# A change to a kernel

A Trainium2 kernel in raw Bass. Each change is traced through the code before it is run; then its result is given, and at the end why.

## The inputs

From the reference program:

~~~python
D_MODEL = 2048
BATCH = 1
SEQ = 512
DEPTH = 1
CHUNK = 64
D_MIX = D_MODEL
SB_HEADS = 8
SB_HEAD_DIM = 128
D_SB = SB_HEADS * SB_HEAD_DIM
POOL_WINDOWS = (2, 4, 8, 16)
POOL_GROUPS = len(POOL_WINDOWS)
D_POOL = D_MIX - D_SB
POOL_GROUP = D_POOL // POOL_GROUPS
D_IN = 4 * D_SB + 2 * D_POOL
Q_BLOCK = 128
EPS = 1e-6
kernel_name = "hybrid_stickbreak_pool_block"
_drawn_inputs = setup_inputs
def setup_inputs(seed: int = 0) -> dict:
    key = jax.random.key(seed)
    ks = jax.random.split(key, 8)
    x = jax.random.normal(ks[0], (BATCH, SEQ, D_MODEL), jnp.float32)
    pre_norm_gain = 1.0 + 0.05 * jax.random.normal(ks[1], (DEPTH, D_MODEL), jnp.float32)
    w_in = jax.random.normal(ks[2], (DEPTH, D_MODEL, D_IN), jnp.float32) * D_MODEL ** -0.5
    w_pool = jax.random.normal(ks[3], (DEPTH, POOL_GROUPS, POOL_GROUP, POOL_GROUP), jnp.float32) * POOL_GROUP ** -0.5
    pool_scale = 1.0 + 0.1 * jax.random.normal(ks[4], (DEPTH, D_POOL), jnp.float32)
    w_out = jax.random.normal(ks[5], (DEPTH, D_MIX, D_MODEL), jnp.float32) * D_MIX ** -0.5
    post_norm_gain = 1.0 + 0.05 * jax.random.normal(ks[6], (DEPTH, D_MODEL), jnp.float32)
    return {"x": x, "pre_norm_gain": pre_norm_gain, "w_in": w_in, "w_pool": w_pool,
            "pool_scale": pool_scale, "w_out": w_out, "post_norm_gain": post_norm_gain}
def setup_inputs(seed=0):
    import zlib
    import numpy as np
    out = dict(_drawn_inputs(seed))
    spreads = {}
    factors = {}
    for name, (base, spread) in spreads.items():
        noise = np.random.default_rng([zlib.crc32(name.encode()), seed]).standard_normal(out[name].shape)
        drawn = base * np.exp(spread * noise) if base else spread * noise
        out[name] = __import__('jax').numpy.asarray(drawn.astype(out[name].dtype))
    for name, factor in factors.items():
        out[name] = (out[name] * factor).astype(out[name].dtype)
    return out
~~~

## The kernel

This version passes the check below. Parts that the changes do not touch are left out, as marked.

~~~python
from contextlib import ExitStack
import concourse.bass as bass
from concourse import mybir
F32 = mybir.dt.float32
F32R = mybir.dt.float32r
ACT = mybir.ActivationFunctionType
ALU = mybir.AluOpType
AX_X = mybir.AxisListType.X
P = 128
BANK = 512
SEQ = 512
D = 2048
KT = D // P
# ... lines 14 to 19 left out
TT = SEQ // P
# ... lines 21 to 25 left out
OUT_CHUNKS = (D // BANK) * KK
SCALE = float(HD) ** -0.5
EPS = 1e-6
# ... lines 29 to 62 left out
LATE_OF = {kind: t for t, kind in enumerate(LATE)}
LAST = LATE_OF[5, 0]
SPLIT_ORDER = list(range(LAST - PAIRS)) + [t for q in range(PAIRS) for t in (LAST - PAIRS + q, LAST + q)]
SPLIT_AT = {t: n for n, t in enumerate(SPLIT_ORDER)}
FORM = 2 * PAIRS
ROW_ORDER = (2, 3, 0, 1)
TAIL_ROWS = (0, 1)
# ... lines 70 to 95 left out
def hybrid_layer(nc, xT, x, pre_gain, w_v, w_heads, w_pool, pool_scale, w_out, post_gain, out):
    with ExitStack() as ctx:
        def sb(name, shape, dt=F32, scope=ctx):
            return scope.enter_context(nc.sbuf_tensor(name, shape, dt))
        def sem(name):
            return ctx.enter_context(nc.semaphore(name))
        with ExitStack() as early:
            fill = sb("fill", [P, P], scope=early)
        with ExitStack() as early:
            sb("x_rows_pad", [P, 5 * OPERAND], scope=early)
            x_rows = sb("x_rows", [P, TT * D], scope=early)
# ... lines 107 to 128 left out
        out_ss = sb("out_ss", [P, TT * 4])
        out_ms = sb("out_ms", [P, TT])
# ... lines 131 to 143 left out
        with ExitStack() as outs:
            post_gain_rows = sb("post_gain_rows", [P, D], scope=outs)
# ... lines 146 to 186 left out
        ps = ctx.enter_context(nc.psum_tensor("ps", [P, 8 * BANK], F32))
# ... lines 188 to 196 left out
        def rows_bank(dc, s):
            return bank((ACC if dc % 2 == 0 else 0) + s)
# ... lines 199 to 220 left out
        v_rows_done = sem("v_rows_done")
        v_drained = sem("v_drained")
        squared = sem("squared")
        ms_ready = sem("ms_ready")
        rstd_ready = sem("rstd_ready")
        rstd_turned = sem("rstd_turned")
        rstd_spread = sem("rstd_spread")
        hn_done = sem("hn_done")
        a_summed = sem("a_summed")
        a_hi_done = sem("a_hi_done")
        a_split = sem("a_split")
        pool_const = sem("pool_const")
        vec_const = sem("vec_const")
        copied = sem("copied")
        combined = sem("combined")
        folded = sem("folded")
        qk_hi_done = sem("qk_hi_done")
        qk_ready = sem("qk_ready")
        scores_done = sem("scores_done")
        z_abs = sem("z_abs")
        z_exp = sem("z_exp")
        z_ln = sem("z_ln")
        softplus_done = sem("softplus_done")
        softplus_masked = sem("softplus_masked")
        softplus_hi = sem("softplus_hi")
        softplus_ready = sem("softplus_ready")
        later_summed = sem("later_summed")
        later_hi_done = sem("later_hi_done")
        later_ready = sem("later_ready")
        v_hi_done = sem("v_hi_done")
        v_ready = sem("v_ready")
        wp_hi_done = sem("wp_hi_done")
        wp_ready = sem("wp_ready")
        logits_done = sem("logits_done")
        weights_exp = sem("weights_exp")
        weights_masked = sem("weights_masked")
        weights_hi = sem("weights_hi")
        weights_ready = sem("weights_ready")
        y_done = sem("y_done")
        y_free = sem("y_free")
        gate_abs = sem("gate_abs")
        gate_exp = sem("gate_exp")
        gate_ln = sem("gate_ln")
        gate_logsig = sem("gate_logsig")
        gate_sig = sem("gate_sig")
        gate_done = sem("gate_done")
        u_summed = sem("u_summed")
        u_window = sem("u_window")
        u_fixed = sem("u_fixed")
        u_mixed = sem("u_mixed")
        mixed_hi_done = sem("mixed_hi_done")
        mixed_ready = sem("mixed_ready")
        pool_done = sem("pool_done")
        pool_free = sem("pool_free")
        mix_hi_done = sem("mix_hi_done")
        mix_split = sem("mix_split")
        o_hi_done = sem("o_hi_done")
        o_split = sem("o_split")
        o_chunk_done = sem("o_chunk_done")
        rows_done = sem("rows_done")
        rows_free = sem("rows_free")
# ... lines 282 to 287 stand in the diff
        s_hi_done = sem("s_hi_done")
        s_split = sem("s_split")
        s3_hi_done = sem("s3_hi_done")
        s3_split = sem("s3_split")
        late_hi_done = sem("late_hi_done")
        late_split = sem("late_split")
        late_done = sem("late_done")
        late_summed = sem("late_summed")
        late_t1 = [sem(f"late_t1_{q}") for q in range(PAIRS)]
        late_t3 = [sem(f"late_t3_{q}") for q in range(PAIRS)]
        kept = sem("kept")
        joined = sem("joined")
        c11_done = sem("c11_done")
        tail_loaded = [sem(f"tail_loaded{s}") for s in TAIL_ROWS]
        POOL_CONSTS = 4
        def turned_part(q):
            return sum1[q * QUADRANT:(q + 1) * QUADRANT, 0:P].rearrange("p (s t) -> p s t", s=TT)
# ... lines 305 to 314 stand in the diff
        def rows_tile_of(s, dc):
            return rows_part(s, dc * BANK, (dc + 1) * BANK)
        def ss_at(s, dc):
            return 4 * s + (0, 1, 3, 2)[dc]
        FORM_TILES = ((2, 2), (2, 3), (3, 2), (3, 3), (0, 3), (1, 3), (0, 2), (1, 2))
        def rows_count(s, dc):
            return TT * dc + s + 1 if dc < 2 else 2 * TT + FORM_TILES.index((s, dc)) + 1
        def late_raw(t, lo=False):
            slot = late_slot(t)
            if slot < RAW_SLOTS:
                return raw_slot(raw_lo if lo else raw, slot)
            if slot < RAW_SLOTS + 2:
                return raw_slot(raw_more_lo if lo else raw_more, slot - RAW_SLOTS)
            return (raw_last_lo if lo else raw_last)[:, :]
        def out_weights_of(dc, q):
            a = q % 2 * QUARTER
            return w_out[KK * dc + q // 2][:, a:a + QUARTER]
        def tail_rows(s, a, b):
            return x_rows[:, s * D + a:s * D + b]
        def late_base(t):
            kind, q = LATE[t]
            if kind == "plain":
                return out_weights_of(1, q)
            return out_weights_of(2 if kind in (0, 1, 5, 6) else 3, q if kind in (0, 1, 4) else PAIRS + q)
        OP_AT = {1: 4, 2: 5, 3: 6}
        def s_operand(lo, op, q):
            a = OP_AT[op] * OPERAND + 2 * q * SEQ
            return a_ops[:, a:a + 2 * SEQ].rearrange(
                "p (k t) -> p k t", k=2)[:, :, lo * HALF:(lo + 1) * HALF]
        def s3_operand(lo, q):
            a = 4 * q * SEQ
            return a_ops[:, a:a + 4 * SEQ].rearrange(
                "p (k t) -> p k t", k=2)[:, :, lo * SEQ + HALF:(lo + 1) * SEQ]
        def mix_pair(q, half, tok):
            k = half * KH + 2 * q
            return mix[:, k * SEQ:(k + 2) * SEQ].rearrange(
                "p (k t) -> p k t", k=2)[:, :, tok * HALF:(tok + 1) * HALF]
        def sum_pair(t):
            return t[:, :].rearrange("p (k t) -> p k t", k=2)
        def mix_tile(k):
            return mix[:, k * SEQ:(k + 1) * SEQ]
        def raw_slot(t, slot):
            return t[:, slot * QUARTER:(slot + 1) * QUARTER]
        def hi_slot(g):
            return w_hi[:, g % HI_SLOTS * QUARTER:(g % HI_SLOTS + 1) * QUARTER]
        def late_hi(t):
            if t < LAST:
                return hi_slot(t)
            a = OP_AT[1] * OPERAND + (t - LAST) * QUARTER
            return a_ops[:, a:a + QUARTER]
        def step_slot(g):
            if g < V_STEPS:
                return g % RAW_SLOTS
            return ROLE[(g - V_STEPS) // PRODUCTS][(g - V_STEPS) % PRODUCTS]
        def out_weights(lo, slot):
            if slot == OUT_SLOTS - 1:
                return (o_lo3 if lo else o_hi3)[:, :]
            a = (4 + slot) * OPERAND + lo * CHUNK
            return a_ops[:, a:a + CHUNK]
        def mix_part(k, lo):
            a = (2 * k + lo) * SEQ
# ... lines 376 to 400 left out
        def _(sp):
# ... lines 402 to 404 left out
            def load_x_rows(s):
                sp.dma_start(x_rows[:, s * D:(s + 1) * D], x[s]).then_inc(x_rows_loaded[s], 16)
# ... lines 407 to 491 left out
            for t in range(LATE_SLOTS, LATE_STEPS + 4):
                sp.wait_ge(late_done, t - LATE_SLOTS + 1)
                load_late(t)
                if t == LATE_STEPS - 1:
                    sp.wait_ge(late_done, LATE_OF[2, PAIRS - 1] + 1)
                    for s in TAIL_ROWS:
                        sp.dma_start(tail_rows(s, 0, D), x[s]).then_inc(tail_loaded[s], 16)
# ... lines 499 to 506 left out
        def _(act):
            act.dma_start(pre_gain_col[:, :], pre_gain).then_inc(gain_loaded, 16)
            act.preload_act_table_set("natural_log_exp_and_others")
            def x_hi_of(i):
# ... lines 511 to 514 left out
                act.activation(x_hi[i % X_SLOTS][:, :], mix_tile(k), ACT.Copy,
                               scale=pre_gain_col[:, k:k + 1]).then_inc(x_hi_done, 1)
# ... lines 517 to 532 left out
            def square_of(s):
                rows = x_rows[:, s * D:(s + 1) * D]
# ... lines 535 to 559 left out
            def v_drain(g, s):
# ... lines 561 to 567 left out
                act.activation(dst, bank(V_BANK[g][s]).rearrange("p (h d) -> p h d", h=KC), ACT.Copy,
                               scale=rstd_col[:, s:s + 1]).then_inc(v_drained, 1)
# ... lines 570 to 611 left out
            def copy_out(u, p):
# ... lines 613 to 619 left out
                elif p == 1:
                    if u > 0:
                        act.wait_ge(folded, 3 * u)
                    act.activation(p1_neg[:, :], src, ACT.Copy, scale=-1.0).then_inc(copied, 1)
                elif p == 2:
                    if r in (2, 4):
                        act.wait_ge(u_mixed, h + 1)
                    act.activation(p2_copy(u), src, ACT.Copy, scale=-1.0).then_inc(copied, 1)
# ... lines 628 to 634 left out
            def q_hi_of(h, u):
                act.wait_ge(combined, 4 * u + 4)
                act.activation(q_hi[:, :], q_raw[:, :], ACT.Copy, scale=SCALE).then_inc(qk_hi_done, 1)
            def softplus_exp(h):
# ... lines 639 to 641 left out
                act.activation(tri[:, :], tri[:, :], ACT.Exp, scale=-1.0).then_inc(z_exp, 1)
            def softplus_ln(h):
                act.wait_ge(z_exp, h + 1)
                act.activation(tri[:, :], tri[:, :], ACT.Ln, bias=1.0).then_inc(z_ln, 1)
# ... lines 646 to 667 left out
            def gate_softplus(h, which):
# ... lines 669 to 679 left out
                act.activation(gate_work[:, :], gate_work[:, :], ACT.Exp, scale=-1.0).then_inc(gate_exp, 1)
                act.wait_ge(gate_exp, n + 1)
                act.activation(gate_work[:, :], gate_work[:, :], ACT.Ln, bias=1.0).then_inc(gate_ln, 1)
# ... lines 683 to 847 left out
            def rows_square(s, dc):
                n = rows_count(s, dc)
                if dc == 0:
                    act.wait_ge(*((rows_done, s + 1) if s < TT - 1 else (o_chunk_done, KK)))
                    src = rows_bank(dc, s)
                elif dc == 1:
                    act.wait_ge(*((rows_done, TT + s) if s < TT - 1 else (late_done, FORM)))
                    src = rows_bank(dc, s)
                elif (s, dc) in ((0, 2), (1, 2)):
                    act.wait_ge(c11_done, s + 1)
                    src = form_bank(5, s)
                elif (s, dc) in ((0, 3), (1, 3)):
                    act.wait_ge(late_done, LATE_OF[3, PAIRS - 1] + 1)
                    src = form_bank(3, s)
                else:
                    act.wait_ge(joined, 6 + FORM_TILES.index((s, dc)) + 1)
                    src = rows_tile_of(s, dc)
                if n > 1:
                    act.wait_ge(rows_squared, n - 1)
                at = ss_at(s, dc)
                junk = work[:, :]
                if (s, dc) == (0, 3):
                    act.activation(junk, src, ACT.Square, scale=not_first[:, 0:1],
                                   accum_out=out_ss[:, at:at + 1]).then_inc(rows_squared, 1)
                else:
                    act.activation(junk, src, ACT.Square,
                                   accum_out=out_ss[:, at:at + 1]).then_inc(rows_squared, 1)
            def keep_of(p, i):
                if p == 0:
                    act.wait_ge(late_done, LATE_OF[p, PAIRS - 1] + 1)
                else:
                    act.wait_ge(joined, 2 + i + 1)
                act.wait_ge(s3_split, PAIRS)
                if p == 0:
                    act.activation(rows_tile_of(i, 3), form_bank(0, i), ACT.Copy).then_inc(kept, 1)
                else:
                    act.activation(rows_tile_of(2 + i, 3), form_bank(1, i), ACT.Copy,
                                   scale=-1.0).then_inc(kept, 1)
            for q in range(PAIRS):
                s_hi_of(q, 1)
                s_hi_of(q, 2)
            for q in range(PAIRS):
                s_hi_of(q, 3)
                if q < 2:
                    late_hi_of(q)
            for t in range(LAST - 2):
                late_hi_of(t + 2)
                if t + 2 >= LAST - PAIRS:
                    late_hi_of(t + 2 + PAIRS)
                if t == 0:
                    for s in range(TT):
                        rows_square(s, 0)
                if PAIRS <= t < 2 * PAIRS:
                    s3_hi_of(t - PAIRS)
                if t == FORM:
                    for s in range(TT):
                        rows_square(s, 1)
                if t == LATE_OF[0, PAIRS - 1] + 1:
                    keep_of(0, 0)
                    keep_of(0, 1)
                if t == LATE_OF[6, PAIRS - 1] + 1:
                    keep_of(1, 0)
                    keep_of(1, 1)
# ... lines 911 to 918 stand in the diff
            dve.memset(ones_col[:, :], 1.0).then_inc(vec_const, 1)
            dve.memset(not_first[:, :], 1.0).then_inc(vec_const, 1)
            dve.wait_ge(vec_const, 3)
            dve.memset(not_first[0:1, :], 0.0).then_inc(vec_const, 1)
            dve.memset(neg_not_first[:, :], -1.0).then_inc(vec_const, 1)
            dve.wait_ge(vec_const, 5)
            dve.memset(neg_not_first[0:1, :], 0.0).then_inc(vec_const, 1)
            VEC = 6
            def x_lo_of(i):
                k = V_ORDER[i]
                dve.wait_ge(x_hi_done, i + 1)
                dve.scalar_tensor_tensor(x_lo[i % X_SLOTS][:, :], mix_tile(k), pre_gain_col[:, k:k + 1],
                                         x_hi[i % X_SLOTS][:, :].bitcast(F32),
                                         ALU.mult, ALU.subtract).then_inc(x_split, 1)
            def w_lo_of(g):
                dve.wait_ge(w_hi_done, g + 1)
                slot = step_slot(g)
                dve.tensor_tensor(raw_slot(raw_lo, slot), raw_slot(raw, slot), hi_slot(g).bitcast(F32),
                                  ALU.subtract).then_inc(w_split, 1)
            def w_sum(u, p):
                if p == 2:
                    dve.wait_ge(step_done, step_of(u - 1, 5) + 1 if u else 15)
                    dve.wait_ge(raw_loaded[ROLE[u][3]], TURN[u, 3])
                    dve.wait_ge(t1_summed, 16 * (u + 1))
                    a, b = 1, 3
                else:
                    dve.wait_ge(step_done, step_of(u - 1, 6) + 1 if u else 16)
                    dve.wait_ge(raw_loaded[ROLE[u][5]], TURN[u, 5])
                    dve.wait_ge(w_summed, 2 * u + 1)
                    a, b = 2, 5
                dve.tensor_tensor(raw_slot(raw, ROLE[u][p]), raw_slot(raw, ROLE[u][a]),
                                  raw_slot(raw, ROLE[u][b]), ALU.add).then_inc(w_summed, 1)
            def pairs(t, q, half, tok):
                k = half * KH + 2 * q
                return t[:, k * SEQ:(k + 2) * SEQ].rearrange(
                    "p (k t) -> p k t", k=2)[:, :, tok * HALF:(tok + 1) * HALF]
            def operand(lo, op, q):
                a = op * OPERAND + 2 * q * SEQ
                return a_ops[:, a:a + 2 * SEQ].rearrange(
                    "p (k t) -> p k t", k=2)[:, :, lo * HALF:(lo + 1) * HALF]
            def split3(t):
                return t.rearrange("p (k t) -> p k t", k=2)
            def hn_of(q):
                if q == 0:
                    dve.wait_ge(rstd_spread, QUADRANTS * QUADRANTS)
                for k in (2 * q, 2 * q + 1, KH + 2 * q, KH + 2 * q + 1):
                    dve.scalar_tensor_tensor(mix_tile(k), mix_tile(k), pre_gain_col[:, k:k + 1],
                                             rstd_rows[:, :], ALU.mult, ALU.mult).then_inc(hn_done, 1)
                dve.wait_ge(hn_done, 4 * (q + 1))
                if q > 0:
                    dve.wait_ge(a_split, PRODUCTS * (q - 1) + S4 + 1)
                dve.tensor_tensor(split3(sum1[:, :]), pairs(mix, q, 1, 1), pairs(mix, q, 0, 1),
                                  ALU.subtract).then_inc(a_summed, 1)
            def a_sums(q):
                dve.wait_ge(a_summed, 4 * q + 1)
                dve.scalar_tensor_tensor(split3(sum2[:, :]), split3(sum1[:, :]), -1.0,
                                         pairs(mix, q, 0, 0), ALU.mult,
                                         ALU.subtract).then_inc(a_summed, 1)
                a21 = pairs(mix, q, 0, 1)
                dve.tensor_tensor(a21, pairs(mix, q, 0, 0), a21, ALU.subtract).then_inc(a_summed, 1)
            def a_sum4(q):
                dve.wait_ge(a_split, PRODUCTS * q + R1 + 1)
                dve.wait_ge(a_summed, 4 * q + 2)
                dve.scalar_tensor_tensor(split3(sum1[:, :]), pairs(mix, q, 1, 0), -1.0,
                                         split3(sum2[:, :]), ALU.mult,
# ... lines 984 to 1001 left out
            for i in (1, 2, 3):
                x_lo_of(i)
                w_lo_of(i)
                if i == 2:
# ... lines 1006 to 1008 left out
                    for g, w in enumerate(WINDOWS):
                        dve.tensor_scalar(count_fix[:, g * MAX_WINDOW:(g + 1) * MAX_WINDOW],
                                          positions[:, :], float(w), 1.0, ALU.mult,
# ... lines 1012 to 1015 left out
            dve.tensor_scalar(ms_col[:, :], ss_col[:, :], 1.0 / D, EPS, ALU.mult,
                              ALU.add).then_inc(ms_ready, 1)
# ... lines 1018 to 1052 left out
            def fold_c22(u):
# ... lines 1054 to 1056 left out
                dve.tensor_tensor(n2[:, HALF:SEQ], p1_neg[:, 0:HALF], p1_neg[:, HALF:SEQ],
                                  ALU.add).then_inc(folded, 1)
            def combine(u, p):
# ... lines 1060 to 1063 left out
                if p == 3:
# ... lines 1065 to 1071 left out
                    dve.tensor_tensor(n2[:, 0:HALF], n2[:, 0:HALF], n2[:, HALF:SEQ],
                                      ALU.add).then_inc(folded, 1)
# ... lines 1074 to 1077 left out
                elif p == 5:
                    kept = p0_copy(u)
                    dve.tensor_tensor(kept, kept, src, ALU.add).then_inc(combined, 1)
# ... lines 1081 to 1083 left out
                    dve.tensor_tensor(n1[:, 0:HALF], kept[:, 0:HALF], kept[:, HALF:SEQ],
                                      ALU.add).then_inc(folded, 1)
                else:
                    dve.wait_ge(copied, 4 * u + 4)
                    dve.tensor_tensor(n1[:, HALF:SEQ], src[:, 0:HALF], n1[:, HALF:SEQ],
                                      ALU.add).then_inc(combined, 1)
# ... lines 1090 to 1093 left out
            def q_lo_of(h):
                dve.wait_ge(qk_hi_done, 2 * h + 2)
                dve.scalar_tensor_tensor(q_lo[:, :], q_raw[:, :], SCALE, q_hi[:, :].bitcast(F32),
                                         ALU.mult, ALU.subtract).then_inc(qk_ready, 1)
            def softplus_of(h):
                dve.wait_ge(z_ln, h + 1)
                dve.scalar_tensor_tensor(tri[:, :], scores, 0.0, tri[:, :],
                                         ALU.max, ALU.add).then_inc(softplus_done, 1)
            def later_sum_of(h, u):
# ... lines 1103 to 1106 left out
                dve.tensor_tensor(later_sum[:, :], tri[:, START[1] + P:START[1] + WIDTH[1]],
                                  tri[:, START[2]:START[2] + WIDTH[2]], ALU.add).then_inc(later_summed, 1)
                dve.wait_ge(later_summed, 2 * h + 1)
                dve.tensor_tensor(later_sum[:, P:HALF], later_sum[:, P:HALF],
                                  tri[:, START[3]:START[3] + P], ALU.add).then_inc(later_summed, 1)
# ... lines 1112 to 1128 left out
            def y_of(h):
                dve.wait_ge(y_done, h + 1)
                dve.wait_ge(gate_done, 2 * h + 2)
                dve.tensor_tensor(mix_tile(h), bank(Y), mix_tile(h), ALU.mult).then_inc(y_free, 1)
# ... lines 1133 to 1137 left out
            def gate_of(h, which):
                dve.wait_ge(gate_sig, 2 * h + which + 1)
                tile = mix_tile(h if which else HEADS + h)
                dve.tensor_tensor(tile, tile, gate_work[:, :], ALU.mult).then_inc(gate_done, 1)
            def u_window_of(z):
# ... lines 1143 to 1150 left out
                dve.tensor_tensor_scan(cumsum[:, MAX_WINDOW:], ones_col[:, 0:1].to_broadcast([P, SEQ]),
                                       src, 0.0, ALU.mult, ALU.add).then_inc(u_summed, 1)
# ... lines 1153 to 1156 left out
            def u_mixed_of(z):
                i = z // 2
                dve.wait_ge(u_window, z + 1)
                dve.tensor_tensor(work[:, 0:MAX_WINDOW], work[:, 0:MAX_WINDOW],
                                  count_fix[:, i * MAX_WINDOW:(i + 1) * MAX_WINDOW],
                                  ALU.mult).then_inc(u_fixed, 1)
                dve.wait_ge(u_fixed, z + 1)
                dve.scalar_tensor_tensor(work[:, :], work[:, :], 1.0 / WINDOWS[i], mix_tile(HEADS + z),
                                         ALU.mult, ALU.subtract).then_inc(u_mixed, 1)
# ... lines 1166 to 1173 left out
            def pool_of(i, t):
# ... lines 1175 to 1179 left out
                dve.scalar_tensor_tensor(rows, bank(POOL + t), pool_scale_col[:, 2 * i + t:2 * i + t + 1],
                                         rows, ALU.mult, ALU.mult).then_inc(pool_free, 1)
# ... lines 1182 to 1289 left out
            o_lo_of(1)
            combine(LAST_UNIT, 6)
            gate_logsig_of(h, 0)
            for k in (8, 9, 10, 11):
                mix_lo_of(k)
            gate_of(h, 0)
            gate_logsig_of(h, 1)
            weights_lo_of(h)
            pool_of(GROUPS - 1, 0)
            pool_of(GROUPS - 1, 1)
            gate_of(h, 1)
            for k in (12, 13, 4, 5, 6):
                mix_lo_of(k)
            y_of(h)
            o_lo_of(2)
            for k in (14, 15, 7):
                mix_lo_of(k)
            o_lo_of(3)
            def s_sums(q):
                if q == 0:
                    dve.wait_ge(y_free, HEADS)
                    dve.wait_ge(pool_free, 2 * GROUPS)
                    dve.wait_ge(mix_split, KT)
                    dve.wait_ge(step_done, STEPS)
                else:
                    dve.wait_ge(s_split, 2 * q)
                a11, a21 = mix_pair(q, 0, 0), mix_pair(q, 0, 1)
                dve.tensor_tensor(sum_pair(o_sum[0]), mix_pair(q, 1, 1), a21,
                                  ALU.subtract).then_inc(s_summed, 1)
                dve.wait_ge(s_summed, 3 * q + 1)
                dve.scalar_tensor_tensor(sum_pair(o_sum[1]), sum_pair(o_sum[0]), -1.0, a11,
                                         ALU.mult, ALU.subtract).then_inc(s_summed, 1)
                dve.tensor_tensor(a21, a11, a21, ALU.subtract).then_inc(s_summed, 1)
            def s4_sums(q):
                t = sum_pair(o_sum[q % 2])
                dve.wait_ge(s_split, 2 * PAIRS + max(q - 1, 0))
                dve.tensor_tensor(t, mix_pair(q, 1, 1), mix_pair(q, 1, 0), ALU.subtract).then_inc(s_summed, 1)
                dve.wait_ge(s_summed, 3 * PAIRS + 2 * q + 1)
                dve.tensor_tensor(t, t, mix_pair(q, 0, 1), ALU.add).then_inc(s_summed, 1)
            def s_lo_of(q, op):
                dve.wait_ge(s_hi_done, 2 * PAIRS + q + 1 if op == 3 else 2 * q + op)
                src = o_sum[q % 2] if op == 3 else o_sum[op - 1]
                dve.tensor_tensor(s_operand(1, op, q), sum_pair(src), s_operand(0, op, q).bitcast(F32),
                                  ALU.subtract).then_inc(s_split, 1)
            def s3_lo_of(q):
                dve.wait_ge(s3_hi_done, q + 1)
                dve.tensor_tensor(s3_operand(1, q), mix_pair(q, 0, 1), s3_operand(0, q).bitcast(F32),
                                  ALU.subtract).then_inc(s3_split, 1)
            def late_lo_of(t):
                dve.wait_ge(late_hi_done, SPLIT_AT[t] + 1)
                dve.tensor_tensor(late_raw(t, True), late_raw(t), late_hi(t).bitcast(F32),
                                  ALU.subtract).then_inc(late_split, 1)
            def late_sum(p, q):
                t = LATE_OF[p, q]
                dve.wait_ge(raw_loaded[late_slot(t)], TURN["late", t])
                if p == 2:
                    dve.wait_ge(late_t1[q], 16)
                else:
                    dve.wait_ge(late_summed, 2 * q + 1)
                dve.tensor_tensor(late_raw(t), late_raw(t), late_raw(t - 1), ALU.add).then_inc(late_summed, 1)
            def rows_gain(s, dc):
                gain = post_gain_rows[:, dc * BANK:(dc + 1) * BANK]
                dst = rows_tile_of(s, dc)
                dve.wait_ge(rows_squared, rows_count(s, dc))
                if dc < 2:
                    src = rows_bank(dc, s)
                elif (s, dc) in ((0, 2), (1, 2)):
                    src = form_bank(5, s)
                elif (s, dc) in ((0, 3), (1, 3)):
                    src = form_bank(3, s)
                else:
                    src = dst
                if (s, dc) in ((0, 3), (1, 3)):
                    dve.scalar_tensor_tensor(dst, src, neg_not_first[:, 0:1] if s == 0 else -1.0, gain,
                                             ALU.mult, ALU.mult).then_inc(rows_free, 1)
                else:
                    dve.tensor_tensor(dst, src, gain, ALU.mult).then_inc(rows_free, 1)
            def join_e2(i):
                dve.wait_ge(late_done, LATE_OF[2, PAIRS - 1] + 1)
                dve.wait_ge(kept, i + 1)
                e = rows_tile_of(i, 3)
                dve.tensor_tensor(e, form_bank(2, i), e, ALU.add).then_inc(joined, 1)
            def join_f(i):
                dve.wait_ge(late_done, LATE_OF[6, PAIRS - 1] + 1)
                dve.tensor_tensor(rows_tile_of(2 + i, 2), form_bank(6, i), rows_tile_of(i, 3),
                                  ALU.add).then_inc(joined, 1)
            def join_h(i):
                dve.wait_ge(late_done, LATE_OF[1, PAIRS - 1] + 1)
                dve.wait_ge(joined, i + 1)
                dve.tensor_tensor(form_bank(1, i), form_bank(1, i), rows_tile_of(i, 3),
                                  ALU.add).then_inc(joined, 1)
            def join_second(i):
                dve.wait_ge(late_done, LATE_OF[4, PAIRS - 1] + 1)
                dve.wait_ge(joined, 6)
                dve.wait_ge(kept, 2 + i + 1)
                f, g = rows_tile_of(2 + i, 2), rows_tile_of(2 + i, 3)
                dve.tensor_tensor(f, form_bank(4, i), f, ALU.add).then_inc(joined, 1)
                dve.tensor_tensor(g, g, form_bank(4, i), ALU.subtract).then_inc(joined, 1)
            def row_mean(s):
                dve.wait_ge(rows_squared, rows_count(s, 3))
                dve.tensor_reduce(out_ms[:, s:s + 1], out_ss[:, 4 * s:4 * s + 4], AX_X,
                                  ALU.add).then_inc(out_summed, 1)
                dve.wait_ge(out_summed, s - 1)
                dve.tensor_scalar(out_ms[:, s:s + 1], out_ms[:, s:s + 1], 1.0 / D, EPS, ALU.mult,
                                  ALU.add).then_inc(out_ms_ready, 1)
            for q in range(PAIRS):
                s_sums(q)
                s_lo_of(q, 1)
                s_lo_of(q, 2)
            for q in range(PAIRS):
                s4_sums(q)
                s_lo_of(q, 3)
                if q < 2:
                    late_lo_of(q)
            dve.wait_ge(rows_gain_loaded, 16)
            for t in range(LAST - 2):
                if LATE[t + 2][0] == 1:
                    late_sum(2, LATE[t + 2][1])
                if LATE[t + 2][0] == 2:
                    late_sum(6, LATE[t + 2][1])
                if t == LATE_OF[2, PAIRS - 1] + 1:
                    join_e2(0)
                    join_e2(1)
                late_lo_of(t + 2)
                if t == 0:
                    dve.wait_ge(s_summed, 5 * PAIRS)
                    for s in range(TT):
                        rows_gain(s, 0)
                if PAIRS <= t < 2 * PAIRS:
                    s3_lo_of(t - PAIRS)
                if t == FORM:
                    for s in range(TT):
                        rows_gain(s, 1)
                if t == LATE_OF[2, PAIRS - 1] + 1:
                    join_h(0)
                    join_h(1)
                if t == LATE_OF[6, PAIRS - 1] + 1:
                    join_f(0)
                    join_f(1)
                if t == LATE_OF[4, PAIRS - 1] + 1:
                    join_second(0)
                    join_second(1)
                if t + 2 >= LAST - PAIRS:
                    late_lo_of(t + 2 + PAIRS)
            for n in range(4):
                rows_gain(*FORM_TILES[n])
            row_mean(2)
            row_mean(3)
            def row_final(s):
                n = ROW_ORDER.index(s)
                for dc in range(TT):
                    dve.wait_ge(rows_free, rows_count(s, dc))
                dve.wait_ge(out_rstd_ready, n + 1)
                for a, b in final_pieces(s):
                    if s in TAIL_ROWS:
                        dve.wait_ge(tail_loaded[s], 16)
                        residual = tail_rows(s, a, b)
                    else:
                        t = LATE_STEPS + 2 * n + a // QUARTER
                        dve.wait_ge(raw_loaded[late_slot(t)], TURN["late", t])
                        residual = late_raw(t)[:, a % QUARTER:a % QUARTER + b - a]
                    rows = rows_part(s, a, b)
                    dve.scalar_tensor_tensor(rows, rows, out_rstd[:, s:s + 1], residual,
                                             ALU.mult, ALU.add).then_inc(final_done, 1)
            row_final(2)
            for i in range(2):
# ... lines 1456 to 1471 stand in the diff
        def _(pool):
            pool.iota(positions[:, :], [[1, MAX_WINDOW]], base=1, channel_multiplier=0,
                      allow_small_or_imprecise_dtypes=True).then_inc(pool_const, 1)
            pool.memset(fill[:, :], -1.0).then_inc(pool_const, 1)
            pool.wait_ge(pool_const, 2)
            pool.tensor_copy(neg_ones[:, :], fill[:, :]).then_inc(pool_const, 1)
            pool.affine_select(out=neg_tri[:, :], in_=fill[:, :], compare_op=ALU.is_ge, fill=0.0, base=0,
                               pattern=[[-1, P]], channel_multiplier=1).then_inc(pool_const, 1)
            pool.wait_ge(ms_ready, 1)
            pool.wait_ge(vec_const, 1)
            pool.tensor_tensor(rstd_col[:, :], ms_col[:, :], neg_half[:, 0:1].to_broadcast([P, TT]),
                               ALU.pow).then_inc(rstd_ready, 1)
            def mask(done):
                for first, step in ((START[0], START[1] - START[0]), (START[3], START[2] - START[3])):
                    sq = tri[:, first:first + 2 * step].rearrange("p (b c) -> p b c", b=2)[:, :, 0:P]
                    pool.affine_select(out=sq, in_=sq, compare_op=ALU.is_gt, fill=0.0, base=0,
                                       pattern=[[0, 2], [1, P]], channel_multiplier=-1).then_inc(done, 1)
            def add_b(u, p, done):
                slot = ROLE[u][p]
                a = 0 if p == 1 else QUARTER
                pool.wait_ge(raw_loaded[slot], TURN[u, p])
                if u:
                    pool.wait_ge(w_hi_done, step_of(u - 1, p) + 1)
                pool.dma_start(raw_slot(raw, slot), w_heads[unit_chunks(u)[1]][:, a:a + QUARTER],
                               accum_op=ALU.add).then_inc(done, 16)
            add_b(0, 1, t1_summed)
            add_b(0, 4, t3_summed)
            for u in range(UNITS):
                i, r = u // UNIT_KINDS, u % UNIT_KINDS
                h0 = 2 * i
                if r in (0, 2) and u:
                    h = h0 - 1 if r == 0 else h0
                    pool.wait_ge(weights_exp, h + 1)
                    mask(weights_masked)
                if u < LAST_UNIT:
                    add_b(u + 1, 1, t1_summed)
                if r in (1, 4):
                    pool.wait_ge(softplus_done, h0 + 1 if r == 1 else h0 + 2)
                    mask(softplus_masked)
                if u < LAST_UNIT:
                    add_b(u + 1, 4, t3_summed)
            pool.wait_ge(weights_exp, HEADS)
            mask(weights_masked)
            def add_late(p, q):
                t = LATE_OF[p, q]
                pool.wait_ge(raw_loaded[late_slot(t)], TURN["late", t])
                pool.dma_start(late_raw(t), out_weights_of(3, q if p == 1 else PAIRS + q),
                               accum_op=ALU.add).then_inc((late_t1 if p == 1 else late_t3)[q], 16)
            for q in range(PAIRS):
                add_late(1, q)
# ... lines 1522 to 1528 stand in the diff
                row_rstd(n, s)
        @block.tensor
        def _(pe):
            def three(dst, sta, mov, first, last):
                pe.matmul(dst, sta[0], mov[0], start=first, stop=False, skip_group_check=True)
                pe.matmul(dst, sta[0], mov[1], start=False, stop=False, skip_group_check=True)
                return pe.matmul(dst, sta[1], mov[0], start=False, stop=last, skip_group_check=True)
            def both(pair, a, b):
                return pair[0][:, a:b], pair[1][:, a:b]
            def values_step(i):
                slot = i % RAW_SLOTS
                hi, lo = hi_slot(i), raw_slot(raw_lo, slot)
                xh, xl = x_hi[i % X_SLOTS], x_lo[i % X_SLOTS]
                if i == 0:
                    for g in range(2):
                        pe.wait_ge(*((w0_hi_done, 1) if g == 0 else (w_hi_done, 1)))
                        pe.wait_ge(x_hi_done, 1)
                        for s in range(TT):
                            pe.matmul(bank(V_BANK[g][s]), xh[:, s * P:(s + 1) * P],
                                      hi[:, g * BANK:(g + 1) * BANK], start=True, stop=False,
                                      skip_group_check=True)
                    pe.wait_ge(x_split, 1)
                    for g in range(2):
                        pe.wait_ge(*((w0_split, 1) if g == 0 else (w_split, 1)))
                        for s in range(TT):
                            cols = slice(g * BANK, (g + 1) * BANK)
                            pe.matmul(bank(V_BANK[g][s]), xh[:, s * P:(s + 1) * P], lo[:, cols],
                                      start=False, stop=False, skip_group_check=True)
                            mm = pe.matmul(bank(V_BANK[g][s]), xl[:, s * P:(s + 1) * P], hi[:, cols],
                                           start=False, stop=False, skip_group_check=True)
                    mm.then_inc(step_done, 1)
                    return
                if i < V_STEPS - 1:
                    def one(s, g, x, w):
                        return pe.matmul(bank(V_BANK[g][s]), x[:, s * P:(s + 1) * P],
                                         w[:, g * BANK:(g + 1) * BANK], start=False, stop=False,
                                         skip_group_check=True)
                    pe.wait_ge(x_hi_done, i + 1)
                    pe.wait_ge(w_hi_done, i + 1)
                    for s in range(TT):
                        for g in range(2):
                            one(s, g, xh, hi)
                    pe.wait_ge(x_split, i + 1)
                    for s in range(TT):
                        for g in range(2):
                            one(s, g, xl, hi)
                    pe.wait_ge(w_split, i + 1)
                    for s in range(TT):
                        for g in range(2):
                            mm = one(s, g, xh, lo)
                    mm.then_inc(step_done, 1)
                    return
                pe.wait_ge(x_split, i + 1)
                pe.wait_ge(w_split, i + 1)
                for s in range(TT):
                    for g in range(2):
                        mm = three(bank(V_BANK[g][s]), both((xh, xl), s * P, (s + 1) * P),
                                   both((hi, lo), g * BANK, (g + 1) * BANK), False, True)
                        if (s, g) != (TT - 1, 1):
                            mm.then_inc(v_rows_done, 1)
# ... lines 1589 to 1701 left out
            def rows_tile(dc, s, c):
                slot = (KK * dc + c) % OUT_SLOTS
                hi, lo = out_weights(0, slot), out_weights(1, slot)
                for k in range(KC):
                    tile = OUT_KK[c] * KC + k
                    mm = three(rows_bank(dc, s), both((mix_part(tile, 0), mix_part(tile, 1)), s * P, (s + 1) * P),
# ... lines 1708 to 1794 left out
            for i in range(2):
# ... lines 1796 to 1799 left out
                mm.then_inc(c11_done, 1)
def kernel(x, pre_norm_gain, w_in, w_pool, pool_scale, w_out, post_norm_gain):
# ... lines 1802 to 1813 left out
    arrays = {
        "xT": features_first(x.T).reshape(P, KT * SEQ),
        "x": x.reshape(TT, P, D),
# ... lines 1817 to 1822 left out
        "post_gain": np.asarray(post_norm_gain).reshape(D),
# ... lines 1824 to 1828 left out
    out = nc.dram_tensor("out", (TT, P, D), F32, kind="ExternalOutput").ap()
    hybrid_layer(nc, out=out, **args)
    result = run_bass_kernel_spmd(nc, [arrays], core_ids=[0])
    return result.results[0]["out"].reshape(1, SEQ, D)
~~~

## The check

Each version is built for the chip and then run in the instruction-level simulator with its race detector on. The run must end, and the outputs must be finite and agree with the reference within bounds. A version can fail by a data race, a semaphore race, a deadlock, NaN or inf, wrong values, a read of memory that it has not written, or a refusal by the build. The simulator fills memory that was never written with NaN and refuses most reads of bytes that still belong to an earlier tile.

## Change 1, to the kernel above

~~~diff
--- before.py
+++ after.py
@@ -282,6 +282,7 @@
         rows_squared = sem("rows_squared")
         out_summed = sem("out_summed")
         out_ms_ready = sem("out_ms_ready")
+        tail_ms_ready = sem("tail_ms_ready")
         out_rstd_ready = sem("out_rstd_ready")
         final_done = sem("final_done")
         s_summed = sem("s_summed")
@@ -305,10 +306,10 @@
         def rstd_part(to, q):
             return rstd_rows[to * QUADRANT:(to + 1) * QUADRANT, :].rearrange(
                 "p (s q t) -> p s q t", s=TT, q=QUADRANTS)[:, :, q, :]
-        FINAL_PIECES = 2
+        LAST_CUTS = (0, 256, 1024, 1536, 1792, D)
         def final_pieces(s):
-            n = 2 * FINAL_PIECES if s == TAIL_ROWS[-1] else FINAL_PIECES
-            return [(i * D // n, (i + 1) * D // n) for i in range(n)]
+            cuts = LAST_CUTS if s == TAIL_ROWS[-1] else (0, D // 2, D)
+            return list(zip(cuts, cuts[1:]))
         def rows_part(s, a, b):
             at = (KH + 2 * s) * SEQ + a if a < D // 2 else 2 * s * SEQ + a - D // 2
             return mix[:, at:at + b - a]
@@ -911,8 +912,16 @@
                 if t == LATE_OF[4, PAIRS - 1] + 1:
                     for n in range(4):
                         rows_square(*FORM_TILES[n])
-            for n in range(4, 8):
+            def tail_mean(n, s):
+                act.wait_ge(rows_squared, rows_count(s, 2))
+                act.wait_ge(out_summed, 2 + 2 * n + 2)
+                act.activation(out_ms[:, s:s + 1], out_ss[:, 4 * s + 3:4 * s + 4], ACT.Identity,
+                               bias=out_ms[:, s:s + 1], scale=1.0 / D).then_inc(tail_ms_ready, 1)
+            for n in range(4, 6):
                 rows_square(*FORM_TILES[n])
+            for n, s in enumerate(TAIL_ROWS):
+                rows_square(s, 2)
+                tail_mean(n, s)
         @block.vector
         def _(dve):
             dve.memset(neg_half[:, :], -0.5).then_inc(vec_const, 1)
@@ -1456,16 +1465,12 @@
                 rows_gain(i, 3)
             row_final(3)
             for n, s in enumerate(TAIL_ROWS):
+                dve.wait_ge(rows_squared, rows_count(s, 3))
                 dve.tensor_reduce(out_ms[:, s:s + 1], out_ss[:, 4 * s:4 * s + 3], AX_X,
                                   ALU.add).then_inc(out_summed, 1)
                 dve.wait_ge(out_summed, 2 + 2 * n + 1)
-                dve.tensor_scalar(out_ms[:, s:s + 1], out_ms[:, s:s + 1], D * EPS, None,
+                dve.tensor_scalar(out_ms[:, s:s + 1], out_ms[:, s:s + 1], 1.0 / D, EPS, ALU.mult,
                                   ALU.add).then_inc(out_summed, 1)
-                dve.wait_ge(out_summed, 2 + 2 * n + 2)
-                dve.wait_ge(rows_squared, rows_count(s, 2))
-                dve.tensor_scalar(out_ms[:, s:s + 1], out_ss[:, 4 * s + 3:4 * s + 4],
-                                  out_ms[:, s:s + 1], 1.0 / D, ALU.add,
-                                  ALU.mult).then_inc(out_ms_ready, 1)
                 rows_gain(s, 2)
                 row_final(s)
         @block.gpsimd
@@ -1522,7 +1527,10 @@
             for q in range(PAIRS):
                 add_late(4, q)
             def row_rstd(n, s):
-                pool.wait_ge(out_ms_ready, n + 1)
+                if s in TAIL_ROWS:
+                    pool.wait_ge(tail_ms_ready, s + 1)
+                else:
+                    pool.wait_ge(out_ms_ready, n + 1)
                 pool.tensor_tensor(out_rstd[:, s:s + 1], out_ms[:, s:s + 1], neg_half[:, 0:1],
                                    ALU.pow).then_inc(out_rstd_ready, 1)
             for n, s in enumerate(ROW_ORDER):
~~~

### Trace

1. The hunks in order.
   - One new semaphore, `tail_ms_ready`.
   - `final_pieces`: row tile 1 gets cuts 0, 256, 1024, 1536, 1792, 2048 (five pieces, was four). The others keep two halves, and the name `FINAL_PIECES` goes.
   - ScalarE: the loop over n = 4..7 becomes n = 4, 5, then `rows_square(s, 2)` and a new `tail_mean(n, s)` for s = 0, 1. It reads `out_ss` column 4s+3 and `out_ms` column s, and writes `out_ms`.
   - VectorE tail: a wait on `rows_squared` is added and the scaling changes to 1/D and EPS. The last `tensor_scalar` goes with its two waits and its increment of `out_ms_ready`.
   - Pool: `row_rstd` waits on `tail_ms_ready` for tail rows.

2. Cuts against storage. `rows_part` places columns below 1024 at `(KH + 2 * s) * SEQ + a` and the others at `2 * s * SEQ + a - D // 2`. Does a piece cross 1024? The pieces are (0,256), (256,1024), (1024,1536), (1536,1792), (1792,2048), and none crosses. They cover 2048 columns with no gap. The residual for s = 1 is `tail_rows(s, a, b)`, a plain slice of the same length behind `tail_loaded[1]` at 16. Rows 2 and 3 get (0,1024), (1024,2048), exactly the former pieces, so `a // QUARTER` is unchanged.

3. Consumers of the pieces. `final_done` now counts 2+2+2+5 = 11 instead of 10. The SP lines that wait on it and store (499 to 506) are left out, so their count, and whether they name `FINAL_PIECES`, cannot be read. Nothing printed still uses the removed name, and no fault is charged on unseen lines.

4. `rows_squared` numbers. `rows_count` gives 13 for (0,3), 14 for (1,3), 15 for (0,2) and 16 for (1,2). The former loop over `FORM_TILES[4..7]` had the order (0,3), (1,3), (0,2), (1,2). The new order of squares is identical, with `tail_mean(0,0)` between the last two and `tail_mean(1,1)` at the end. `rows_square(0,2)` waits for 14 and raises 15; `rows_square(1,2)` waits for 15 and raises 16. The counts agree.

5. `out_summed` numbers. `row_mean(2)` raises 1 and waits s-1 = 1; `row_mean(3)` raises 2 and waits 2. Tail n = 0: the reduce raises 3, the wait is for 3, and `tensor_scalar` raises 4. Tail n = 1: 5, wait 5, then 6. `tail_mean` waits `2 + 2 * n + 2`, which is 4 and 6. Can another increment meet 4 early? All increments come from VectorE, whose queue the Trainium skill (PSUM page) calls strict FIFO, and a wait on 3 stands before the fourth. The fifth is issued later, so 4 means row 0's partial mean is written, and 6 means row 1's is.

6. Operands of `tail_mean(0, 0)`. The input `out_ss[:, 3:4]` is the accumulator column of (0,2), since `ss_at` maps dc = 2 to 3. The instruction waits for `rows_squared` 15, so the same-engine read after write is closed by a semaphore. The bias `out_ms[:, 0:1]` comes from VectorE behind 4. The output is the same [P,1] element as the bias; one element per partition is read before its result can be written. For row 1: column 7, `rows_squared` 16, `out_summed` 6.

7. Operand legality and function. ScalarE computes `func(scale * in + bias)`; the ScalarE page of the Trainium skill allows a [128,1] bias operand and says identity is in every set as filler. The preloaded `natural_log_exp_and_others` set therefore needs no exchange. All operands are fp32 SBUF on full partitions. The operation is legal.

8. Arithmetic. VectorE reduces columns 4s..4s+2, which hold dc 0, 1 and 3, then forms sum3/2048 + 1e-6. ScalarE adds ss/2048. The total is (sum of four)/2048 + EPS. The former form was (sum3 + D*EPS + ss)/D, the same quantity up to rounding.

9. VectorE's reduce over columns 0..2. Are those columns complete? The added wait asks for 13 (row 0) and 14 (row 1), and the dc 0 and 1 squares have counts up to 8. ScalarE may be writing column 3 meanwhile, which the reduce does not touch. For row 1, columns 4..6 are read while column 7 may be written. No overlap.

10. What left with the removed `tensor_scalar`: a wait on `rows_squared` 15 or 16. The following `rows_gain(s, 2)` has its own `dve.wait_ge(rows_squared, rows_count(s, dc))`, so the read of `form_bank(5, s)` still follows ScalarE's read, and the bank conflict stays closed. The other removed wait, on 4 or 6, guarded only the removed `tensor_scalar`'s read and write of `out_ms`, which have gone. No later VectorE instruction touches that column.

11. Pool. Order is (2, 3, 0, 1). Rows 2 and 3 wait for `out_ms_ready` 1 and 2, both raised by `row_mean`. Row 0 waits for `tail_ms_ready` 1 and row 1 for 2, with `s + 1` matching ScalarE's order 0, 1. Pool reads `out_ms` column s after ScalarE's final write. It raises `out_rstd_ready` 3 and 4, what `row_final` asks with `ROW_ORDER.index(s) + 1`. VectorE's earlier write is ordered transitively through `out_summed`.

12. Does the new ScalarE wait on VectorE close a cycle? ScalarE at `tail_mean(0)` needs 4. VectorE reaches that after `row_final(2)`, `rows_gain(0,3)`, `rows_gain(1,3)` and `row_final(3)`. Those need `rows_squared` up to 14, already issued by ScalarE; `out_rstd_ready` up to 2, from Pool on `out_ms_ready`; and residual loads. None depends on `tail_mean`. VectorE then does `rows_gain(0,2)` (15, raised before `tail_mean(0)`) and `row_final(0)`, which needs `out_rstd_ready` 3 from `tail_mean(0)`, itself needing only 4. Row 1: its reduce needs 14, the `tensor_scalar` after it gives 6, then `rows_gain(1,2)` needs 16, which ScalarE raises after `tail_mean(0)`. The chain advances at every link.

13. ScalarE neighbours: `rows_square(1,2)` writes `work` and `out_ss` column 7; `tail_mean(0)` touches column 3 and `out_ms` column 0. They are disjoint even if overlapped in the pipe. `tail_mean(1)` uses `out_ms` column 1, apart from anything Pool reads for row 0.

14. Weighing. No printed access is left unordered and no count disagrees. The riskiest new access is ScalarE's in-place update of `out_ms`, closed by `act.wait_ge(out_summed, 2 + 2 * n + 2)` before it and `pool.wait_ge(tail_ms_ready, s + 1)` after. The remaining doubt is the unprinted store loop with five uneven pieces. The forecast is that the version passes.

Verdict before the run: it passes the check (chance of passing: 90 in 100).

### Result

The version passed the check. It also gave the right result on a Trainium2 chip.

## Why change 1 passed

A near version failed with a data race:

~~~text
PsumBankConflict: PSUM bank conflict (core 0): DVE READ(ps) and the earlier Activation READ(ps) both use PSUM bank 4, partitions 0-31, and nothing orders them: the earlier instruction is Activation instruction #556 and engine DVE is only synchronized with Activation instructions through #555.
Prior Instruction I-1882 : ACT Activation wait:S[rows_squared]>=14 out=[dt.float32@work_set:[[512, 128], [1, 512]], dt.float32@out_ss_set+3:[[16, 128], [1, 1]]] in=[dt.float32@ps_set+2048:[[4096, 128], [1, 512]], 0, 1, 0] func=ActivationFunctionType.Square  update:S[rows_squared]++1
[cut]
~~~

From that version to this one:

~~~diff
--- before.py
+++ after.py
@@ -1360,8 +1360,5 @@
                 gain = post_gain_rows[:, dc * BANK:(dc + 1) * BANK]
                 dst = rows_tile_of(s, dc)
-                if s in TAIL_ROWS and dc == 2:
-                    dve.wait_ge(c11_done, s + 1)
-                else:
-                    dve.wait_ge(rows_squared, rows_count(s, dc))
+                dve.wait_ge(rows_squared, rows_count(s, dc))
                 if dc < 2:
                     src = rows_bank(dc, s)
~~~

The weakest place is the PSUM read in `rows_gain(s, 2)`. The change removes the old `dve.wait_ge(rows_squared, rows_count(s, 2))` that stood just before it. The wait added before the reduce asks only for `rows_count(s, 3)`, which is 13 or 14. So VectorE can arrive while ScalarE is still squaring `form_bank(5, s)`. What holds is the wait inside `rows_gain`: `dve.wait_ge(rows_squared, rows_count(s, dc))`, 15 for row 0 and 16 for row 1.

The near version replaced that line, for tail rows with dc == 2, by `dve.wait_ge(c11_done, s + 1)`. That orders VectorE after the matmul but not after the square. Its message names Activation #556, waiting for `rows_squared` 14, reading `ps_set+2048` (2048 / 512 = bank 4) and writing `out_ss_set+3`. That is the square of (0, 2). VectorE was synchronized only through #555, likely the square of (1, 3). The message does not print the VectorE instruction; it is likely the multiply of `rows_gain(0, 2)`.

The deciding rule is in the message and in the Trainium skill's PSUM page: two engines may not use one bank and quadrant at once, two reads included. The skill page reports this collision as a hardware error on the chip; the near version on a chip is not run.

The trace in hindsight. The forecast was right. Step 10 decided it: it listed the waits lost with the removed `tensor_scalar` and found the one inside `rows_gain`, exactly the line the near version lacked. Step 14 instead ranked the in-place `out_ms` update as riskiest; that access is ordered as it said, by `out_summed` 4 and 6 and `tail_ms_ready` 1 and 2. Step 3 left open the store loop for 11 pieces, on left-out lines, and step 14 kept that doubt; the pass settles it for the simulator, and the chip run gave the right result too.

To carry over. When a change removes a VectorE instruction with its waits, check that the next PSUM read on that engine still waits for the other engine's last access to the bank, a read included; where that access comes after the producing matmul, a wait on the matmul does not give that order.
